# A change to a kernel

A Trainium2 kernel in raw Bass. Each change is traced through the code before it is run; then its result is given, and at the end why.

## The inputs

From the reference program:

~~~python
D_MODEL = 1024
BATCH = 1
SEQ = 256
DEPTH = 2
N_MIXERS = 3
NORM_EPS = 1e-6
ROPE_THETA = 500000.0
NEG_INF = -1e30
POS_OFFSET_MAX = 4096
DILATED_PAIRS = ((128, 1), (512, 4), (2048, 16))
A_GROUPS = len(DILATED_PAIRS)
A_HEAD_DIM = 128
A_HEADS = D_MODEL // A_HEAD_DIM
ROT_DIM = A_HEAD_DIM // 4
B_HEAD_DIM = 64
B_HEADS = D_MODEL // B_HEAD_DIM
B_DECAY_LORA = 64
B_ICLR_LORA = 64
B_GATE_LORA = 128
B_N_MU = 8
B_DECAY_SCALE = math.exp(-0.5)
B_GN_EPS = 64e-5
C_HEADS = D_MODEL // 64
C_Q_LORA = 384
C_KV_LORA = 128
C_NOPE = 64
C_ROPE = ROT_DIM
C_V = 64
Q_BLOCK = 128
D_FF = 2816
N_EXPERTS = 8
TOP_K = 2
D_FF_EXPERT = 3584
kernel_name = "hybrid_dilated_rwkv7_mla_moe_encoder"
~~~

The reference program's inputs, by name, type and shape:

~~~text
x: float32 [1, 256, 1024]
positions: int32 [1, 256]
ln_mix: float32 [2, 1024]
ln_ffn: float32 [2, 1024]
a_wqkv: float32 [1, 1024, 9216]
a_qk_norm: float32 [1, 2, 3, 128]
a_wo: float32 [1, 1024, 1024]
b_mu: float32 [1, 8, 1024]
b_wrkv: float32 [1, 3, 1024, 1024]
b_w0: float32 [1, 2, 1024]
b_w1: float32 [1, 2, 1024, 64]
b_w2: float32 [1, 2, 64, 1024]
b_a0: float32 [1, 2, 1024]
b_a1: float32 [1, 2, 1024, 64]
b_a2: float32 [1, 2, 64, 1024]
b_g1: float32 [1, 1024, 128]
b_g2: float32 [1, 128, 1024]
b_kk: float32 [1, 1024]
b_ka: float32 [1, 1024]
b_rk: float32 [1, 1024]
b_lnx: float32 [1, 2, 1024]
b_wo: float32 [1, 1024, 1024]
c_wa: float32 [0, 1024, 544]
c_qa_norm: float32 [0, 384]
c_kva_norm: float32 [0, 128]
c_wq_b: float32 [0, 384, 1536]
c_wkv_b: float32 [0, 128, 2048]
c_qk_norm: float32 [0, 2, 96]
c_wo: float32 [0, 1024, 1024]
f_w13: float32 [1, 1024, 5632]
f_w2: float32 [1, 2816, 1024]
m_router: float32 [1, 1024, 8]
m_w13: float32 [1, 8, 1024, 7168]
m_w2: float32 [1, 8, 3584, 1024]
~~~

## The kernel

This version passes the check below. Parts that the changes do not touch are left out, as marked.

~~~python
import math
from contextlib import ExitStack, contextmanager
import numpy as np
import concourse.bass as bass
from concourse import mybir
F32 = mybir.dt.float32
I32 = mybir.dt.int32
ALU = mybir.AluOpType
ACT = mybir.ActivationFunctionType
AX = mybir.AxisListType.X
P = 128
D = 1024
S = 256
T = S // P
KB = D // P
# ... lines 16 to 24 left out
RH = 64
RQ = 256
NQ = D // RQ
RHD = D // RH
LORA = 64
GN_EPS = 64e-5
# ... lines 31 to 75 left out
    first, last = (i < P // 2)[:, None].astype(np.float32), (i >= P // 2)[:, None].astype(np.float32)
# ... lines 77 to 79 left out
class Steps:
    def __init__(self, eng, sem):
        self.eng, self.sem, self.n, self.off = eng, sem, 0, 0
    def link(self, ins):
        self.n += 1
        ins.then_inc(self.sem, 1)
        self.eng.wait_ge(self.sem, self.off + self.n)
    @contextmanager
    def repeated(self, i, times, each):
        start, self.off = self.n, i * each
        yield
        assert self.n - start == each, f"links in a turn: {self.n - start}"
        self.n, self.off = start + each * times, 0
def expert_plan(first):
# ... lines 94 to 101 stand in the diff
    order, u = [], first
    pairs = -(-groups // 2)
    for p in range(pairs):
        for g in range(2 * p, min(2 * p + 2, groups)):
            order.append(("up", g, u)); u += 1
        if p:
            order.append(("down", p - 1, u)); u += 1
    order.append(("down", pairs - 1, u))
    return order
def build(nc, x_in, pos_in, const_in, mask_in, vec_in, rows_in, qk_rows, qk_cols, wqkv, awo, wrkv, w0, w1, w2, a0, a1, a2,
          g1, g2, bwo, fw13, fw2, router, mw13, mw2, out):
    ctx = ExitStack()
    with ctx:
        arena = ctx.enter_context(nc.sbuf_tensor("arena", [P, 53200], F32))
        ps = ctx.enter_context(nc.psum_tensor("ps", [P, 8, 512], F32))
        def sem(name):
            return ctx.enter_context(nc.semaphore(name))
        class Region:
            def __init__(self, at, end):
                self.at, self.end = at, end
            def take(self, *shape, parts=P):
                n = math.prod(shape)
                v = arena[0:parts, self.at:self.at + n]
                self.at += n
                assert self.at <= self.end, (self.at, self.end)
                if len(shape) > 1:
                    names = "abcd"[:len(shape)]
                    v = v.rearrange(f"p ({' '.join(names)}) -> p {' '.join(names)}",
                                    **{n: s for n, s in zip(names, shape)})
                return v
        fixed = Region(0, 53200)
        ring = [fixed.take(SLOT) for _ in range(R)]
        x = fixed.take(T, D)
        const = fixed.take(C_ALL)
        vec = fixed.take(96)
        qkc = fixed.take(6)
# ... lines 138 to 143 stand in the diff
            return const[:, C_TRI + n * P:C_TRI + (n + 1) * P]
        m = Region(union, 53200)
        hT = m.take(KB, S)
        qT = m.take(GROUPS, 4, S)
        kT = m.take(GROUPS, 4, S)
        v = m.take(T, GROUPS, 512)
        attn = m.take(T, D)
        oT = m.take(KB, S)
# ... lines 152 to 163 left out
        xn = m.take(T, D)
# ... lines 165 to 176 left out
        pick = m.take(2, T, P)
# ... lines 178 to 184 left out
        rkv = m.take(3, T, D)
        loraT = [m.take(S, parts=LORA + 1) for _ in range(4)]
        sgT = m.take(S)
        after_pre = m.at
        hR = m.take(KB, S)
        d_f = m.take(KB, S)
        d_b = m.take(KB, S)
        d_c = m.take(KB, S)
        mx = m.take(2, KB, S)
        lw1 = m.take(4, KB, LORA)
        lg1 = m.take(KB, P)
        m = Region(after_pre, 53200)
        lent0 = Region(0, SLOT)
        par_l, par_g, rows = [], [], []
# ... lines 199 to 202 left out
        gate = lent0.take(T, RQ)
        w_ = lent0.take(T, RQ)
        b_ = lent0.take(T, RQ)
        mixo = m.take(T, D)
        kkn = m.take(T, RQ)
        vq = m.take(T, RQ)
        half_power = m.take(8)
        y_sum = m.take(T, RQ)
        small = m.take(64)
        lent = Region(3 * SLOT, R * SLOT)
        def stream(m, lent):
# ... lines 214 to 228 left out
            for n in ("Mo", "G", "D2T"):
                o[n] = m.take(4, P)
            o["D"], o["D2"] = o["six"][:, 0], o["six"][:, 1]
            o["S0"] = m.take(4, RH)
            o["pm"] = m.take(2)
            return o
        st = [stream(m, lent), stream(m, lent)]
        m = Region(after_pre + 4 * RQ + RQ + 5 * RQ + T * D, 53200)
        moT = m.take(KB, S)
        slot_full = [sem(f"slot_full{i}") for i in range(R)]
        in_x, in_const, in_small, out_done = sem("in_x"), sem("in_const"), sem("in_small"), sem("out_done")
        dve_step, act_step, pool_step = sem("dve_step"), sem("act_step"), sem("pool_step")
        rms_ss, rms_ms, rms_rt, rms_xn, rms_tp, rms_h = (sem("rms_" + n) for n in ("ss", "ms", "rt", "xn", "tp", "h"))
        tables, qkgain = sem("tables"), sem("qkgain")
        proj_ready, proj_taken = sem("proj_ready"), sem("proj_taken")
        sq_ready, ms_ready, rt_ready, qn_ready, rope_ready = (sem(n) for n in ("sq_ready", "ms_ready", "rt_ready", "qn_ready", "rope_ready"))
        qkT_ps, qkT_sb = sem("qkT_ps"), sem("qkT_sb")
        sc_ps, masked, maxed, prob_rdy, pT_ps, pT_sb, o_ps, o_sb = (sem(n) for n in ("sc_ps", "masked", "maxed", "prob_rdy", "pT_ps", "pT_sb", "o_ps", "o_sb"))
        oT_ps, oT_sb = sem("oT_ps"), sem("oT_sb")
        wo_ps, x_done = sem("wo_ps"), sem("x_done")
        gu_ps, sg_sb, hid_sb, dn_ps, dn_taken = (sem(n) for n in ("gu_ps", "sg_sb", "hid_sb", "dn_ps", "dn_taken"))
        lg_ps, lg_sb, lg_ex = (sem(n) for n in ("lg_ps", "lg_sb", "lg_ex"))
        chosen_ok, place_ps, over_ok, zero_ok = (sem(n) for n in ("chosen_ok", "place_ps", "over_ok", "zero_ok"))
        pick_ok, pickT_ps, pickT_sb, picked_ps, picked_sb = (sem(n) for n in ("pick_ok", "pickT_ps", "pickT_sb", "picked_ps", "picked_sb"))
        up_ps, sge_sb, hide_sb, hidT_ps, hidT_sb, down_ps, y_sb, back_ps, back_sb = (
            sem(n) for n in ("up_ps", "sge_sb", "hide_sb", "hidT_ps", "hidT_sb", "down_ps", "result_sb", "back_ps", "back_sb"))
        experts_done = sem("experts_done")
        in_lora, d_ready, mix_ready, mix_ps, mix_sb, ones_ok = (sem(n) for n in ("in_lora", "d_ready", "mix_ready", "mix_ps", "mix_sb", "ones_ok"))
# ... lines 257 to 263 stand in the diff
        def turn(c, d, each=1):
            return c * (2 * each) + (d - 1) * each
        STAGES = ["za", "cum", "end", "tA", "tB", "X", "gm", "D2", "D2T", "D4", "D4T", "G2", "D8", "G3", "G4",
                  "E", "ET", "E2", "E2T", "E4T", "z0", "z1", "z2", "z3", "u", "y", "st"]
        stage = {n: Pair(n) for n in STAGES}
        ops_ok = [sem(f"ops_ok{d}") for d in range(2)]
        ke_ok = [sem(f"ke_ok{d}") for d in range(2)]
        g1_ok = [sem(f"g1_ok{d}") for d in range(2)]
        ex_ok = [sem(f"ex_ok{d}") for d in range(2)]
        in_router = sem("in_router")
        gate_sb, kk_ok, kd_ok, sum_ok = sem("gate_sb"), sem("kk_done"), sem("kd_done"), sem("sum_ok")
        bonus_ok = sem("bonus_ok")
        vq_ok, pad_ok = sem("vq_ok"), sem("pad_ok")
# ... lines 277 to 293 left out
        BWO0 = u0
# ... lines 295 to 299 left out
        def arrived(eng, u, rounds=0):
            eng.wait_ge(slot_full[u % R], rounds * 32 + (u // R + 1) * 32)
        def unit(u):
            return ring[u % R]
# ... lines 304 to 438 left out
        def _(pe):
            mm = pe.matmul
            def run(o, pairs, **kw):
                for n, (a, b) in enumerate(pairs):
                    last = mm(o, a, b, start=(n == 0), stop=(n == len(pairs) - 1))
                return last
# ... lines 445 to 452 left out
            def back_transposes(src, bank0, done, wait):
                pe.wait_ge(*wait)
                for b in range(4):
                    for f in range(2):
                        for t in range(T):
                            c = (2 * b + f) * P
                            last = pe.transpose(ps[:, bank0 + b, f * S + t * P:f * S + (t + 1) * P], src[:, t, c:c + P], ident)
                    last.then_inc(done, 1)
            def out_projection(n0, u0, srcT, ready):
                pe.wait_ge(*ready)
                for n in range(2):
                    arrived(pe, u0 + n)
                    w = unit(u0 + n).rearrange("p (k n) -> p k n", n=512)
                    for t in range(T):
                        run(ps[:, 2 * n + t, :], [(srcT[:, k, t * P:(t + 1) * P], w[:, k, :]) for k in range(KB)]).then_inc(wo_ps, 1)
            def ff_units(plan, src, gu0, dn0, rounds, off_gu, off_dn, taken, last_rows):
                for kind, n, u in plan:
# ... lines 470 to 482 left out
                    else:
                        rows = last_rows if (kind, n) == plan[-1][:2] else 512
# ... lines 485 to 498 left out
            pe.wait_ge(rms_h, 8)
            for hg in range(HG):
# ... lines 501 to 510 left out
                for j in range(18):
# ... lines 512 to 519 left out
                    run(ps[:, c % 2, :], [(hT[:, k, t * P:(t + 1) * P], w[:, k, :]) for k in range(KB)]).then_inc(proj_ready, 1)
# ... lines 521 to 524 left out
                def scores(j):
# ... lines 526 to 531 left out
                    run(ps[:, 4 + c % 2, S + P:512], [(qT[:, 2, h, q], kT[:, 2, h, q])]).then_inc(sc_ps, 1)
# ... lines 533 to 549 left out
            back_transposes(attn, 0, oT_ps, (o_sb, 16))
            out_projection(0, U_QKV, oT, (oT_sb, 4))
            rms_transposes(1, attn)
            pe.wait_ge(rms_h, 16)
            ff_units(plan0, hT, 0, 0, 0, 0, 0, (rms_h, 16), FF % 512)
            rms_transposes(2, mx.rearrange("p a k s -> p a (k s)")[:, :, 0:D])
            pe.wait_ge(in_lora, 80)
            for j in range(8):
# ... lines 558 to 564 stand in the diff
                else:
                    for n in range(2):
                        u = RKV0 + 2 * (j - 5) + n
                        arrived(pe, u)
                        w = unit(u).rearrange("p (k n) -> p k n", n=512)
                        for t in range(T):
# ... lines 571 to 573 left out
                            run(ps[:, 2 + c % 2, :], [(mx[:, j % 2, k, t * P:(t + 1) * P], w[:, k, :]) for k in range(KB)]).then_inc(rkv_ps, 1)
            pe.wait_ge(mix_sb, 5)
            pe.wait_ge(rkv_sb, 12)
            def head_turn(q, b2, i):
# ... lines 578 to 584 left out
                for d in range(2):
                    b = 4 * d
                    o = st[d]
                    pe.wait_ge(stage["za"].sb, turn(q + 1, d, 2))
# ... lines 589 to 597 left out
                for s in range(2):
                    k = q * 2 + (s + 1)
                    def need(d, name):
                        pe.wait_ge(stage[name].sb, turn(k, d))
# ... lines 602 to 607 left out
                    for d in range(2):
                        o, t, b = st[d], tile(d), 4 * d
                        pe.wait_ge(ops_ok[d], q * 4 + 4)
                        if s:
                            pe.wait_ge(stage["st"].sb, turn(q + 1, d, 4))
# ... lines 613 to 622 left out
                    for d in range(2):
                        o, b = st[d], 4 * d
                        need(d, "tA")
                        pe.wait_ge(stage["tB"].sb, turn(k, d, 2))
# ... lines 627 to 629 left out
                    for h in range(4):
                        for d in range(2):
                            o, b = st[d], 4 * d
                            bank = b + (3, 0, 1, 3)[h]
                            if h == 0 and s:
                                pe.wait_ge(stage["y"].sb, turn(k - 1, d))
                            if h == 3:
                                pe.wait_ge(stage["gm"].sb, q * 16 + (8 * s + d + 1))
                            ar = o["AR"][:, h // 2].rearrange("p a b -> p (a b)")
                            run(ps[:, bank, 0:2 * P], [(o["BK"][:, h, 0, :], ar)])
                            run(ps[:, bank, 2 * P:4 * P], [(o["BK"][:, h, 1, :], ar)]).then_inc(stage["gm"].ps, 1)
# ... lines 641 to 696 left out
                    for d in range(2):
                        o, t = st[d], tile(d)
                        need(d, "u")
                        if s and d == 0:
                            for t2 in range(T):
                                last = run(ps[:, 0, t2 * RQ:(t2 + 1) * RQ], [(sgT[:, t2 * P:(t2 + 1) * P], par_g[b2])])
                            last.then_inc(gate_ps, 1)
# ... lines 704 to 710 left out
                        if not s:
                            pe.wait_ge(ke_ok[d], q * 2 + 2)
                            for h in range(4):
                                pr, r = h // 2, slice(h % 2 * RH, h % 2 * RH + RH)
                                c = slice(h * RH, (h + 1) * RH)
                                last = run(ps[r, 4 * d, pr * RH:(pr + 1) * RH],
                                           [(o["ke"][:, c], value(t, h)), (o["be"][:, c], o["z"][1][:, c])])
                            last.then_inc(stage["st"].ps, 1)
                pe.wait_ge(gate_sb, q + 1)
                pe.wait_ge(stage["y"].sb, turn(q * 2 + 2, 1))
# ... lines 721 to 728 stand in the diff
            for t in range(T):
                last = run(ps[:, 4, t * EXPERTS:(t + 1) * EXPERTS], [(hT[:, k, t * P:(t + 1) * P], rw[:, k, :]) for k in range(KB)])
            last.then_inc(lg_ps, 1)
            pe.wait_ge(chosen_ok, 1)
            run(ps[:, 5, 0:EXPERTS], [(tri(US), chosen[:, 0, :])])
            run(ps[:, 5, EXPERTS:2 * EXPERTS], [(tri(US), chosen[:, 1, :]), (ones, chosen[:, 0, :])])
            run(ps[:, 5, 2 * EXPERTS:3 * EXPERTS], [(ones, chosen[:, 0, :]), (ones, chosen[:, 1, :])]).then_inc(place_ps, 1)
            pe.wait_ge(zero_ok, 1)
            def gather(c, b):
                pe.wait_ge(pick_ok, c * 2)
                if not isinstance(c, int):
                    pe.wait_ge(back_sb, c * 4 - 4)
# ... lines 741 to 753 stand in the diff
                for n in range(4):
                    t, h = n // 2, n % 2
                    if n >= 2:
                        pe.wait_ge(back_sb, c * 4 + (n - 5))
                    run(ps[:, (4, 7)[n % 2], :], [(pickT[:, b, t, :], yb[:, h * 512:(h + 1) * 512])]).then_inc(back_ps, 1)
            def expert(n, c, b, plan, landed, at_second=None, before_last=None):
                pe.wait_ge(picked_sb, c * 2)
                def hidden(g):
# ... lines 762 to 764 left out
                    for f in range(2):
                        at = g % 2 * 256 + f * P
                        last = pe.transpose(ps[:, 3, at:at + P], hid_e[:, g % 2, f * P:(f + 1) * P], ident)
                    last.then_inc(hidT_ps, 1)
# ... lines 769 to 776 stand in the diff
                        if g >= 3:
                            pe.wait_ge(hide_sb, n * GE + (g - 2))
                        run(ps[:, g % 3, :], [(picked[:, b, k, :], w[:, k, :]) for k in range(KB)]).then_inc(up_ps, 1)
# ... lines 780 to 783 left out
                    else:
                        w = unit(u).rearrange("p (k n) -> p k n", n=D)
# ... lines 786 to 788 left out
                        for h in range(2):
                            for k in range(4):
                                last = mm(ps[:, 5 + h, :], hidT[:, g % 2, k, :], w[:, k, h * 512:(h + 1) * 512],
# ... lines 792 to 802 stand in the diff
            with pe.Fori(0, OVER) as j:
                with pe.If(j < many):
                    def landed(u):
# ... lines 806 to 811 stand in the diff
        def _(act):
            steps = Steps(act, act_step)
            def rms_squares(n, junk):
                for t in range(T):
# ... lines 816 to 823 stand in the diff
                    if not (isinstance(off, int) and c < 2):
                        act.wait_ge(hid_sb, off + (c - 1))
                    act.activation(sg[:, c % 2, :], ps[:, c % 4, 0:S], ACT.Silu).then_inc(sg_sb, 1)
            act.wait_ge(in_x, 16)
            rms_squares(0, probs.rearrange("p a b -> p (a b)"))
            act.wait_ge(tables, 1)
            act.activation(cs[:, 1, :, 16:32], ang[:, 1], ACT.Sin).then_inc(tables, 1)
            act.activation(cs[:, 0, :, 0:16], ang[:, 2], ACT.Sin).then_inc(tables, 1)
            act.wait_ge(qkgain, 1)
            for hg in range(HG):
# ... lines 834 to 841 left out
                for j in range(18):
                    c = hg * 18 + j
                    if j // 2 % 3 < 2:
# ... lines 845 to 851 left out
                        act.activation(stat[:, b + 4:b + 8], stat[:, b:b + 4], ACT.Sqrt).then_inc(rt_ready, 1)
                    if j:
                        move(j - 1)
                for j in range(8):
# ... lines 856 to 858 left out
                    act.activation(probs[:, c % 2, :], probs[:, c % 2, :], ACT.Exp, bias=stat[:, b:b + 1],
                                   accum_out=stat[:, b + 1:b + 2]).then_inc(prob_rdy, 1)
                    act.wait_ge(pT_ps, c + 1)
                    act.activation(pT[:, c % 2].rearrange("p a b -> p (a b)"), ps[:, 6, :], ACT.Copy).then_inc(pT_sb, 1)
            for b in range(4):
                act.wait_ge(oT_ps, b + 1)
                for f in range(2):
                    last = act.activation(oT[:, 2 * b + f, :].rearrange("p (l q r) -> p r q l", q=4, r=4),
                                          ps[:, b, f * S:(f + 1) * S].rearrange("p (r q l) -> p r q l", r=4, q=4), ACT.Copy)
                last.then_inc(oT_sb, 1)
            act.wait_ge(x_done, 4)
            rms_squares(1, probs.rearrange("p a b -> p (a b)"))
            ff_gates(FF // 256, 0, 0)
            act.wait_ge(dn_taken, 4)
            rms_squares(2, d_f.rearrange("p k s -> p (k s)")[:, 0:D])
# ... lines 874 to 881 stand in the diff
                act.activation(rkv[:, c // 4, c % 2, (c // 2 % 2) * 512:(c // 2 % 2 + 1) * 512], ps[:, 2 + c % 2, :], ACT.Copy).then_inc(rkv_sb, 1)
            act.wait_ge(pad_ok, 4)
            def head_turn(q):
                for d in range(2):
                    o, b = st[d], 4 * d
                    act.wait_ge(stage["za"].ps, turn(q + 1, d))
                    for n, name in enumerate(("sig", "a")):
                        act.activation(o[name].rearrange("p t n -> p (t n)"), ps[:, b + n, :], ACT.Sigmoid).then_inc(stage["za"].sb, 1)
                for d in range(2):
                    o, b = st[d], 4 * d
                    act.wait_ge(stage["cum"].ps, turn(q + 1, d))
# ... lines 893 to 895 left out
                    act.wait_ge(stage["end"].ps, turn(q + 1, d))
                    act.activation(o["be"], ps[:, b, 0:RQ], ACT.Exp, scale=-DECAY).then_inc(ex_ok[d], 1)
                    act.activation(o["pm"], ps[:, b, RQ:RQ + 2], ACT.Exp, scale=-DECAY).then_inc(ex_ok[d], 1)
                for s in range(2):
                    k = q * 2 + (s + 1)
                    def out_of(d, name, bank, dst, width=512):
                        act.wait_ge(stage[name].ps, turn(k, d))
                        act.activation(dst, ps[:, 4 * d + bank, 0:width], ACT.Copy).then_inc(stage[name].sb, 1)
                    for d in range(2):
                        out_of(d, "tA", 0, st[d]["AR"].rearrange("p a b c -> p (a b c)"))
                        act.wait_ge(stage["tB"].ps, turn(k, d))
                        for f in range(2):
                            r = slice(f * RH, f * RH + RH)
                            act.activation(st[d]["BK"][r, f::2].rearrange("p a b c -> p a (b c)"),
                                           ps[r, 4 * d + 1, :].rearrange("p (a n) -> p a n", a=2), ACT.Copy).then_inc(stage["tB"].sb, 1)
# ... lines 911 to 918 left out
                act.wait_ge(gate_ps, q + 1)
                act.wait_ge(head_done, q + 1)
                act.activation(gate.rearrange("p t n -> p (t n)"), ps[:, 0, :], ACT.Copy).then_inc(gate_sb, 1)
# ... lines 922 to 924 left out
            for b in range(4):
                act.wait_ge(oT_ps, 5 + b)
                act.activation(moT[:, 2 * b:2 * b + 2, :].rearrange("p a s -> p (a s)"), ps[:, b, :], ACT.Copy).then_inc(oT_sb, 1)
            act.wait_ge(x_done, 8)
# ... lines 929 to 931 left out
            def pickT_out(c, b):
                act.wait_ge(pickT_ps, c)
                act.activation(pickT[:, b].rearrange("p t n -> p (t n)"), ps[:, 4, 0:S], ACT.Copy).then_inc(pickT_sb, 1)
            def expert(n, before_last=None):
                def hidT_out(g):
                    act.wait_ge(hidT_ps, n * GE + (g + 1))
                    act.activation(hidT[:, g // 2 % 2, g % 2 * 2:g % 2 * 2 + 2, :].rearrange("p a b -> p (a b)"),
                                   ps[:, 3, g % 2 * 256:g % 2 * 256 + 256], ACT.Copy).then_inc(hidT_sb, 1)
# ... lines 940 to 950 left out
                act.activation(yb[:, 0:512], ps[:, 5, :], ACT.Copy).then_inc(y_sb, 1)
# ... lines 952 to 963 left out
        def _(dve):
            steps = Steps(dve, dve_step)
            link = steps.link
            def attend(hg, j, c):
# ... lines 968 to 970 left out
                link(dve.reciprocal(stat[:, b + 1:b + 2], stat[:, b + 1:b + 2]))
                dve.wait_ge(o_ps, c + 1)
                col = hg * 512 + h * HEAD
                dve.tensor_scalar(attn[:, t, col:col + HEAD], ps[:, 7, 0:HEAD], stat[:, b + 1:b + 2], None, ALU.mult).then_inc(o_sb, 1)
            def rms_rest(n, xn, gain, dst, permuted=False):
# ... lines 976 to 982 stand in the diff
                    dve.wait_ge(rms_tp, 4 * n + b + 1)
                    for f in range(2):
                        k = 2 * b + f
                        o, src = dst[:, k, :], ps[:, b, f * S:(f + 1) * S]
                        if permuted:
                            o = o.rearrange("p (r q l) -> p l q r", r=4, q=4)
                            src = src.rearrange("p (l q r) -> p l q r", q=4, r=4)
                        dve.tensor_scalar(o, src, vec[:, gain * KB + k:gain * KB + k + 1], None, ALU.mult).then_inc(rms_h, 1)
            def ff_products(groups, gu0, off, hid_of):
                for c in range(gu0, gu0 + 2 * groups):
# ... lines 993 to 997 left out
                    dve.tensor_tensor(hid[:, n // 4 % 2, n % 4, :], sg[:, c % 2, :], ps[:, c % 4, S:2 * S], ALU.mult).then_inc(hid_sb, 1)
# ... lines 999 to 1001 left out
            dve.wait_ge(in_small, 80)
# ... lines 1003 to 1023 left out
            dve.memset(stat[:, 60:61], 0.0).then_inc(tables, 1)
            rms_rest(0, attn, 0, hT, permuted=True)
            dve.wait_ge(tables, 3)
            dve.tensor_copy(cs[:, 0, :, 16:32], cs[:, 0, :, 0:16]).then_inc(tables, 1)
            dve.tensor_scalar(cs[:, 1, :, 0:16], cs[:, 1, :, 16:32], -1.0, None, ALU.mult).then_inc(tables, 1)
            for hg in range(HG):
                for j in range(18):
                    c, kind, g, t = hg * 18 + j, j // 2 % 3, j // 6, j % 2
                    if kind < 2:
# ... lines 1033 to 1036 left out
                        dve.tensor_scalar(stat[:, b:b + 4], stat[:, b:b + 4], 1.0 / HEAD, EPS, ALU.mult, ALU.add).then_inc(ms_ready, 1)
# ... lines 1038 to 1041 left out
                        dve.tensor_tensor(qn[:, n % 2], ps[:, c % 2, :].rearrange("p (h d) -> p h d", h=4),
                                          stat[:, b + 4:b + 8].unsqueeze(2).broadcast_to([P, 4, HEAD]), ALU.mult).then_inc(proj_taken, 1)
# ... lines 1044 to 1046 left out
                for j in range(8):
# ... lines 1048 to 1052 left out
                    dve.scalar_tensor_tensor(probs[:, c % 2, :], ps[:, 4 + c % 2, :], HEAD ** -0.5,
                                             amask[:, t, :], ALU.mult, ALU.add).then_inc(masked, 1)
                    dve.wait_ge(masked, c + 1)
                    link(dve.reduce_max(stat[:, b:b + 1], probs[:, c % 2, :], AX))
                    dve.tensor_scalar(stat[:, b:b + 1], stat[:, b:b + 1], -1.0, None, ALU.mult).then_inc(maxed, 1)
# ... lines 1058 to 1069 stand in the diff
            dve.wait_ge(dn_ps, DN0)
            for t in range(T):
                for h in range(2):
                    c = slice(h * 512, (h + 1) * 512)
                    dve.tensor_tensor(x[:, t, c], x[:, t, c], ps[:, 4 + 2 * t + h, :], ALU.add).then_inc(dn_taken, 1)
            dve.wait_ge(dn_taken, 4)
            rms_rest(2, mx.rearrange("p a k s -> p a (k s)")[:, :, 0:D], 1, hR)
# ... lines 1077 to 1092 stand in the diff
                    dve.wait_ge(rkv_ps, 4)
                for k in range(KB):
                    dve.scalar_tensor_tensor(mx[:, j % 2, k, :], src[:, k, :], vec[:, 32 + mu * KB + k:33 + mu * KB + k], hR[:, k, :],
                                             ALU.mult, ALU.add).then_inc(mix_ready, 1)
# ... lines 1097 to 1099 left out
            def head_turn(q, b2, i):
                if True:
# ... lines 1102 to 1106 left out
                    dve.wait_ge(sum_ok, q + 1)
                    for d in range(2):
                        o = st[d]
                        dve.wait_ge(stage["za"].sb, turn(q + 1, d, 2))
                        link(dve.scalar_tensor_tensor(o["kd"], o["a"], -1.0, row[1], ALU.add, ALU.mult))
                        dve.scalar_tensor_tensor(o["kd"], o["kd"], 1.0, k_, ALU.add, ALU.mult).then_inc(kd_ok, 1)
# ... lines 1113 to 1124 left out
                    for s in range(2):
                        k = q * 2 + (s + 1)
                        def bank(d, n, width=512):
                            return ps[:, 4 * d + n, 0:width]
                        def ready(d, name):
                            dve.wait_ge(stage[name].ps, turn(k, d))
# ... lines 1131 to 1134 left out
                        for d in range(2):
                            o = st[d]
                            ready(d, "X")
                            dve.tensor_tensor(o["D"], four(bank(d, 2)), over((L16, U16)[d]), ALU.mult).then_inc(stage["X"].sb, 1)
                            dve.tensor_tensor(o["Mo"], four(bank(d, 2)), over((LOFF, UOFF)[d]), ALU.mult).then_inc(stage["X"].sb, 1)
                        for h in range(4):
                            for d in range(2):
# ... lines 1142 to 1148 left out
                                dve.tensor_tensor(o["gm"][:, h, 1::2, :], b[:, 1::2], incl.unsqueeze(1).broadcast_to([P, 2, P]), ALU.mult).then_inc(stage["gm"].sb, 1)
                        for d in range(2):
                            o = st[d]
                            dve.wait_ge(stage["gm"].sb, q * 16 + (8 * s + d + 7))
                            dve.tensor_tensor(o["G"], o["DT"], ident.unsqueeze(1).broadcast_to([P, 4, P]), ALU.add).then_inc(g1_ok[d], 1)
                        before = g1_ok
                        for name, b in (("G2", 0), ("G3", 2), ("G4", 3)):
                            for d in range(2):
# ... lines 1157 to 1160 left out
                                else:
                                    dve.wait_ge(stage[before].sb, turn(k, d))
                                dve.tensor_tensor(o["G"], four(bank(d, b)), o["G"], ALU.add).then_inc(stage[name].sb, 1)
                            before = name
                        for name, b, src, dst, before in (("z2", 3, 1, 2, "z1"), ("z3", 1, 2, 0, "z2"), ("u", 2, 0, 1, "z3")):
                            for d in range(2):
                                o = st[d]
                                ready(d, name)
                                dve.wait_ge(stage[before].sb, turn(k, d))
                                dve.tensor_tensor(o["z"][dst], bank(d, b, RQ), o["z"][src], ALU.add).then_inc(stage[name].sb, 1)
                        for d in range(2):
# ... lines 1172 to 1174 left out
                            if s:
                                dve.wait_ge(stage["y"].sb, turn(q * 2 + 1, 1 - d))
                                dve.tensor_tensor(y_sum[:, t, :], bank(d, 3, RQ), y_sum[:, t, :], ALU.add).then_inc(stage["y"].sb, 1)
                            else:
                                dve.wait_ge(head_done, q + 1)
                                dve.tensor_copy(y_sum[:, t, :], bank(d, 3, RQ)).then_inc(stage["y"].sb, 1)
                                dve.wait_ge(stage["st"].ps, turn(q + 1, d))
                                for h in range(4):
                                    pr, r = h // 2, slice(h % 2 * RH, h % 2 * RH + RH)
                                    dve.tensor_scalar(o["S0"][r, h, :], ps[r, 4 * d, pr * RH:(pr + 1) * RH], o["pm"][r, pr:pr + 1], None, ALU.mult).then_inc(stage["st"].sb, 1)
            with dve.Fori(0, NQ // 2) as i:
# ... lines 1186 to 1193 stand in the diff
            link(dve.tensor_copy(logits, ps[:, 4, 0:2 * EXPERTS].rearrange("p (t e) -> p t e", t=T)))
            other = logits.unsqueeze(2).broadcast_to([P, T, EXPERTS, EXPERTS])
            own = logits.unsqueeze(3).broadcast_to([P, T, EXPERTS, EXPERTS])
            tie = const[:, C_TIE:C_TIE + 64].rearrange("p (a b) -> p a b", a=8)
# ... lines 1198 to 1208 left out
            dve.memset(yb[:, 512:D], 0.0).then_inc(y_sb, 1)
# ... lines 1210 to 1212 left out
            dve.tensor_tensor(logits, logits, top.unsqueeze(2).broadcast_to([P, T, EXPERTS]), ALU.subtract).then_inc(lg_sb, 1)
# ... lines 1214 to 1232 left out
            def choose(c, b, where):
                if not isinstance(c, int):
                    dve.wait_ge(picked_ps, c * 2 - 2)
                for t in range(T):
                    dve.tensor_scalar(pick[:, b, t, :], const[:, C_ROW:C_ROW + P], where(t), None, ALU.is_equal).then_inc(pick_ok, 1)
            def picked_out(c, b):
                for half, bank in ((0, 7), (1, 4)):
                    dve.wait_ge(picked_ps, c * 2 + (half - 1))
# ... lines 1241 to 1243 left out
            def add_back(c, weight):
                for n in range(4):
# ... lines 1246 to 1248 left out
                    dve.scalar_tensor_tensor(x[:, t, cols], ps[:, (4, 7)[n % 2], :], weight(t), x[:, t, cols], ALU.mult, ALU.add).then_inc(back_sb, 1)
            def expert(n, at_second=None, before_last=None):
# ... lines 1251 to 1260 left out
                dve.tensor_copy(yb[:, 512:D], ps[:, 6, :]).then_inc(y_sb, 1)
# ... lines 1262 to 1274 left out
                    choose(c, 0, lambda t: place2[:, t, bass.ds(e, 1)])
                    picked_out(c, 0)
                    expert(j + EXPERTS)
                    add_back(c, lambda t: comb[:, t, bass.ds(e + 1, 1)])
# ... lines 1279 to 1292 stand in the diff
                    if kind == 2:
                        continue
                    n = hg * 12 + g * 4 + j % 6
# ... lines 1296 to 1298 left out
                    def along(r):
                        return r.unsqueeze(1).broadcast_to([P, 4, r.shape[-1]])
                    link(pool.tensor_tensor(a, q, along(qkr[:, kind * 3 + g, :]), ALU.mult))
                    pool.tensor_tensor(b1, a, along(cs[:, 0, t, :]), ALU.mult)
# ... lines 1303 to 1308 stand in the diff
                pool.memset(st[d]["S0"], 0.0).then_inc(pad_ok, 1)
            def heads(a):
                return a.rearrange("p t (h n) -> p t h n", n=RH)
            def per_head(n):
                return small[:, n:n + 8].rearrange("p (t h) -> p t h", t=T)
            def spread(n):
                return per_head(n).unsqueeze(3).broadcast_to([P, T, 4, RH])
# ... lines 1316 to 1321 left out
            pool.memset(small, 0.0).then_inc(head_done, 1)
            pool.memset(half_power, -0.5).then_inc(sum_ok, 1)
            pool.wait_ge(sum_ok, 1)
            pool.wait_ge(rkv_sb, 12)
            def unit_kk(q):
# ... lines 1327 to 1336 left out
                pool.tensor_tensor(heads(kkn), heads(kkn), spread(8), ALU.mult).then_inc(kk_ok, 1)
                pool.wait_ge(kk_ok, q + 1)
            unit_kk(0)
            for q in range(NQ):
# ... lines 1341 to 1343 left out
                pool.tensor_tensor(b_, st[0]["kd"], st[1]["kd"], ALU.add).then_inc(bonus_ok, 1)
                pool.wait_ge(bonus_ok, q + 1)
                link(pool.tensor_tensor(b_, b_, rkv[:, 0, :, qs], ALU.mult))
                link(pool.tensor_tensor(b_, b_, row[2], ALU.mult))
                add_up(40, b_)
                for d in range(2):
                    pool.wait_ge(ke_ok[d], 2 * q + 2)
                pool.tensor_tensor(heads(b_), heads(rkv[:, 2, :, qs]), spread(40), ALU.mult).then_inc(sum_ok, 1)
# ... lines 1352 to 1357 stand in the diff
                link(pool.tensor_copy(w_, y))
                add_up(16, w_)
                link(pool.tensor_scalar(small[:, 16:24], small[:, 16:24], 1.0 / RH, None, ALU.mult))
                link(pool.tensor_tensor(heads(y), heads(y), spread(16), ALU.subtract))
                link(pool.tensor_tensor(w_, y, y, ALU.mult))
                add_up(24, w_)
                link(pool.tensor_scalar(small[:, 24:32], small[:, 24:32], 1.0 / RH, GN_EPS, ALU.mult, ALU.add))
                link(pool.tensor_tensor(small[:, 32:40], small[:, 24:32], half_power, ALU.pow))
                link(pool.tensor_tensor(heads(y), heads(y), spread(32), ALU.mult))
                link(pool.tensor_tensor(y, y, row[3], ALU.mult))
                link(pool.tensor_tensor(y, y, row[4], ALU.add))
                link(pool.tensor_tensor(y, y, b_, ALU.add))
# ... lines 1370 to 1376 stand in the diff
    from concourse.bass_utils import run_bass_kernel_spmd
    a = {n: np.asarray(v) for n, v in inputs.items()}
    def by_feature(v):
        return v.reshape(-1, KB, P).transpose(2, 0, 1).reshape(P, -1)
# ... lines 1381 to 1402 left out
~~~

## The check

Each version is built for the chip and then run in the instruction-level simulator with its race detector on. The run must end, and the outputs must be finite and agree with the reference within bounds. A version can fail by a data race, a semaphore race, a deadlock, NaN or inf, wrong values, a read of memory that it has not written, or a refusal by the build. The simulator fills memory that was never written with NaN and refuses most reads of bytes that still belong to an earlier tile.

## Change 1, to the kernel above

~~~diff
--- before.py
+++ after.py
@@ -94,8 +94,8 @@
     order, u = [], first
     for g in range(GE):
         order.append(("up", g, u)); u += 1
-        if g >= 2 and g % 2 == 0:
-            order.append(("down", g // 2 - 1, u)); u += 1
+        if g >= 3 and g % 2:
+            order.append(("down", (g - 3) // 2, u)); u += 1
     order.append(("down", GE // 2 - 1, u))
     return order
 def ff_plan(groups, first):
@@ -138,6 +138,7 @@
         qkr = fixed.take(6, ROT)
         pos_i = fixed.take(T).bitcast(I32)
         stat = fixed.take(64)
+        minus_half = fixed.take(2)
         union = fixed.at
         ident = const[:, C_ID:C_ID + P]
         def tri(n):
@@ -257,7 +258,7 @@
         rkv_ps, rkv_sb = sem("rkv_ps"), sem("rkv_sb")
         head_done = sem("head_done")
         in_par = [sem("in_par0"), sem("in_par1")]
-        gate_ps = sem("gate_ps")
+        gate_ps, gn_ms, gn_rt, db_ready = (sem(n) for n in ("gate_ps", "gn_ms", "gn_rt", "db_ready"))
         class Pair:
             def __init__(self, name):
                 self.ps, self.sb = sem(name + "_ps"), sem(name + "_sb")
@@ -558,7 +559,7 @@
                 pe.wait_ge(mix_ready, (j + 1) * KB)
                 if j < 5:
                     m_rows = LORA if j < 4 else P
-                    w = lw1[:, j] if j < 4 else lg1
+                    w = lw1[:, (0, 2, 1, 3)[j]] if j < 4 else lg1
                     if j >= 2:
                         pe.wait_ge(mix_sb, j - 1)
                     run(ps[0:m_rows, j % 2, 0:S], [(w[:, k, :], mx[:, j % 2, k, :]) for k in range(KB)]).then_inc(mix_ps, 1)
@@ -721,8 +722,28 @@
             with pe.Fori(0, NQ // 2) as i:
                 for b2 in range(2):
                     head_turn(i * 2 + b2, b2, i)
-            back_transposes(mixo, 0, oT_ps, (head_done, NQ + 1))
-            out_projection(1, BWO0, moT, (oT_sb, 8))
+            def mix_transposes(b):
+                for f in range(2):
+                    for t in range(T):
+                        c = (2 * b + f) * P
+                        last = pe.transpose(ps[:, b, f * S + t * P:f * S + (t + 1) * P], mixo[:, t, c:c + P], ident)
+                last.then_inc(oT_ps, 1)
+            w = [unit(BWO0 + n).rearrange("p (k n) -> p k n", n=512) for n in range(2)]
+            for n in range(2):
+                arrived(pe, BWO0 + n)
+            for b in range(4):
+                if b in (0, 3):
+                    pe.wait_ge(head_done, NQ + b // 3)
+                mix_transposes(b)
+                for b in ((b - 1,) if b in (1, 2) else (2, 3) if b == 3 else ()):
+                    pe.wait_ge(oT_sb, 5 + b)
+                    for n in range(2):
+                        for t in range(T):
+                            for k in (2 * b, 2 * b + 1):
+                                last = mm(ps[:, 4 + 2 * n + t, :], moT[:, k, t * P:(t + 1) * P], w[n][:, k, :],
+                                          start=(k == 0), stop=(k == KB - 1))
+                            if b == 3:
+                                last.then_inc(wo_ps, 1)
             rms_transposes(3, xn)
             pe.wait_ge(rms_h, 32)
             pe.wait_ge(in_router, 16)
@@ -741,13 +762,14 @@
                 for t in range(T):
                     last = pe.transpose(ps[:, 4, t * P:(t + 1) * P], pick[:, b, t, :], ident)
                 last.then_inc(pickT_ps, 1)
-                for half, bank in ((0, 7), (1, 4)):
-                    if half:
-                        pe.wait_ge(pickT_sb, c)
-                    for k in range(4):
-                        f = (4 * half + k) * P
-                        last = run(ps[:, bank, k * P:(k + 1) * P], [(xn[:, t, f:f + P], pick[:, b, t, :]) for t in range(T)])
-                    last.then_inc(picked_ps, 1)
+                gather_half(c, b, 0)
+            def gather_half(c, b, half):
+                if half:
+                    pe.wait_ge(pickT_sb, c)
+                for k in range(4):
+                    f = (4 * half + k) * P
+                    last = run(ps[:, (7, 4)[half], k * P:(k + 1) * P], [(xn[:, t, f:f + P], pick[:, b, t, :]) for t in range(T)])
+                last.then_inc(picked_ps, 1)
             def scatter(c, b):
                 pe.wait_ge(y_sb, c * 2)
                 pe.wait_ge(picked_sb, c * 2)
@@ -769,8 +791,10 @@
                 for kind, g, u in plan:
                     if kind == "down" and g == GE // 2 - 1:
                         if before_last:
-                            before_last()
+                            before_last[0]()
                         hidden(GE - 1)
+                        if before_last:
+                            before_last[1]()
                     landed(u)
                     if kind == "up":
                         w = unit(u).rearrange("p (k n) -> p k n", n=512)
@@ -792,11 +816,12 @@
                                           start=(g == 0 and k == 0), stop=(g == GE // 2 - 1 and k == 3), skip_group_check=True)
                         last.then_inc(down_ps, 1)
             gather(1, 0)
+            gather_half(1, 0, 1)
             with pe.Fori(0, EXPERTS // 2) as i:
                 for e in range(2):
                     n = i * 2 + e
                     expert(n, n + 1, e, plans[e], lambda u: arrived(pe, u, i * (2 * U_EXPERT // R)),
-                           lambda: scatter(n + 1, 1 - e), lambda: gather(n + 2, 1 - e))
+                           lambda: scatter(n + 1, 1 - e), (lambda: gather(n + 2, 1 - e), lambda: gather_half(n + 2, 1 - e, 1)))
             scatter(EXPERTS + 1, 1)
             pe.wait_ge(over_ok, 1)
             many = pe.value_load(over_i[0:1, 0:1], min_val=0, max_val=OVER)
@@ -806,6 +831,7 @@
                         pe.wait_ge(slot_full[u % R], j * (32 * over_uses[u % R]) + 32 * (uses[u % R] + u // R + 1))
                     n = j + EXPERTS
                     gather(n + 2, 0)
+                    gather_half(n + 2, 0, 1)
                     expert(n, n + 2, 0, over_plan, landed)
                     scatter(n + 2, 0)
         @block.scalar
@@ -816,8 +842,6 @@
                     if t:
                         act.wait_ge(rms_ss, n * T + t)
                     act.activation(junk, x[:, t, :], ACT.Square, accum_out=stat[:, 4 * n + t:4 * n + t + 1]).then_inc(rms_ss, 1)
-                act.wait_ge(rms_ms, n + 1)
-                act.activation(stat[:, 4 * n + 2:4 * n + 4], stat[:, 4 * n:4 * n + 2], ACT.Sqrt).then_inc(rms_rt, 1)
             def ff_gates(groups, gu0, off):
                 for c in range(gu0, gu0 + 2 * groups):
                     act.wait_ge(gu_ps, off + (c + 1))
@@ -874,8 +898,8 @@
             for j in range(5):
                 act.wait_ge(mix_ps, j + 1)
                 m_rows = LORA if j < 4 else P
-                dst = loraT[j][0:LORA, :] if j < 4 else sgT
-                f = (ACT.Tanh, ACT.Tanh, ACT.Copy, ACT.Copy, ACT.Sigmoid)[j]
+                dst = loraT[(0, 2, 1, 3)[j]][0:LORA, :] if j < 4 else sgT
+                f = (ACT.Tanh, ACT.Copy, ACT.Tanh, ACT.Copy, ACT.Sigmoid)[j]
                 act.activation(dst, ps[0:m_rows, j % 2, 0:S], f).then_inc(mix_sb, 1)
             for c in range(12):
                 act.wait_ge(rkv_ps, c + 1)
@@ -976,7 +1000,6 @@
                 dve.wait_ge(rms_ss, n * T + T)
                 dve.tensor_scalar(stat[:, 4 * n:4 * n + 2], stat[:, 4 * n:4 * n + 2], 1.0 / D, EPS, ALU.mult, ALU.add).then_inc(rms_ms, 1)
                 dve.wait_ge(rms_rt, n + 1)
-                link(dve.reciprocal(stat[:, 4 * n + 2:4 * n + 4], stat[:, 4 * n + 2:4 * n + 4]))
                 for t in range(T):
                     dve.tensor_scalar(xn[:, t, :], x[:, t, :], stat[:, 4 * n + 2 + t:4 * n + 3 + t], None, ALU.mult).then_inc(rms_xn, 1)
                 for b in range(4):
@@ -1058,12 +1081,12 @@
                     if j:
                         attend(hg, j - 1, c - 1)
                 attend(hg, 7, hg * 8 + 7)
-            def add_to_x(n0):
+            def add_to_x(n0, bank0):
                 for n in range(4):
                     h, t = n // 2, n % 2
                     dve.wait_ge(wo_ps, n0 + n + 1)
-                    dve.tensor_tensor(x[:, t, h * 512:(h + 1) * 512], x[:, t, h * 512:(h + 1) * 512], ps[:, n, :], ALU.add).then_inc(x_done, 1)
-            add_to_x(0)
+                    dve.tensor_tensor(x[:, t, h * 512:(h + 1) * 512], x[:, t, h * 512:(h + 1) * 512], ps[:, bank0 + n, :], ALU.add).then_inc(x_done, 1)
+            add_to_x(0, 0)
             dve.wait_ge(x_done, 4)
             rms_rest(1, attn, 2, hT)
             ff_products(FF // 256, 0, 0, 0)
@@ -1077,16 +1100,17 @@
             dve.wait_ge(rms_h, 24)
             dve.tensor_tensor(d_f[:, :, 1:S], hR[:, :, 0:S - 1], hR[:, :, 1:S], ALU.subtract).then_inc(d_ready, 1)
             dve.tensor_scalar(d_f[:, :, 0:1], hR[:, :, 0:1], -1.0, None, ALU.mult).then_inc(d_ready, 1)
-            dve.tensor_tensor(d_b[:, :, 0:S - 1], hR[:, :, 1:S], hR[:, :, 0:S - 1], ALU.subtract).then_inc(d_ready, 1)
-            dve.tensor_scalar(d_b[:, :, S - 1:S], hR[:, :, S - 1:S], -1.0, None, ALU.mult).then_inc(d_ready, 1)
-            dve.wait_ge(d_ready, 4)
-            dve.tensor_tensor(d_c, d_f, d_b, ALU.add).then_inc(d_ready, 1)
-            dve.wait_ge(d_ready, 5)
-            dve.tensor_scalar(d_c, d_c, 0.5, None, ALU.mult).then_inc(d_ready, 1)
             for j in range(4):
                 dve.memset(loraT[j][LORA:LORA + 1, :], 1.0).then_inc(ones_ok, 1)
-            dve.wait_ge(d_ready, 6)
-            for j, (mu, src) in enumerate(((4, d_f), (5, d_b), (6, d_f), (7, d_b), (3, d_c), (0, d_c), (1, d_c), (2, d_c))):
+            dve.wait_ge(d_ready, 2)
+            for j, (mu, src) in enumerate(((4, d_f), (6, d_f), (5, d_b), (7, d_b), (3, d_c), (0, d_c), (1, d_c), (2, d_c))):
+                if j == 2:
+                    dve.wait_ge(db_ready, 2)
+                if j == 4:
+                    dve.tensor_tensor(d_c, d_f, d_b, ALU.add).then_inc(d_ready, 1)
+                    dve.wait_ge(d_ready, 3)
+                    dve.tensor_scalar(d_c, d_c, 0.5, None, ALU.mult).then_inc(d_ready, 1)
+                    dve.wait_ge(d_ready, 4)
                 if j == 2 or j == 3 or j == 4 or j == 5 or j == 6:
                     dve.wait_ge(mix_ps, j - 1)
                 elif j == 7:
@@ -1186,8 +1210,31 @@
                 with steps.repeated(i, NQ // 2, LINKS):
                     for b2 in range(2):
                         head_turn(i * 2 + b2, b2, i)
-            dve.wait_ge(head_done, NQ + 1)
-            add_to_x(4)
+            q, y = NQ - 1, y_sum
+            last_row = [rows[q % 2][:, n, :].unsqueeze(1).broadcast_to([P, T, RQ]) for n in range(5)]
+            def heads(a):
+                return a.rearrange("p t (h n) -> p t h n", n=RH)
+            def per_head(n):
+                return small[:, n:n + 8].rearrange("p (t h) -> p t h", t=T)
+            def spread(n):
+                return per_head(n).unsqueeze(3).broadcast_to([P, T, 4, RH])
+            dve.wait_ge(head_done, NQ)
+            dve.wait_ge(sum_ok, NQ + 1)
+            dve.wait_ge(stage["y"].sb, turn(2 * NQ, 1))
+            link(dve.tensor_reduce(per_head(16), heads(y), AX, ALU.add))
+            link(dve.tensor_scalar(small[:, 16:24], small[:, 16:24], 1.0 / RH, None, ALU.mult))
+            link(dve.tensor_tensor(heads(y), heads(y), spread(16), ALU.subtract))
+            link(dve.tensor_tensor(w_, y, y, ALU.mult))
+            link(dve.tensor_reduce(per_head(24), heads(w_), AX, ALU.add))
+            dve.tensor_scalar(small[:, 24:32], small[:, 24:32], 1.0 / RH, GN_EPS, ALU.mult, ALU.add).then_inc(gn_ms, 1)
+            dve.wait_ge(gn_rt, 1)
+            link(dve.tensor_tensor(heads(y), heads(y), spread(32), ALU.mult))
+            link(dve.tensor_tensor(y, y, last_row[3], ALU.mult))
+            link(dve.tensor_tensor(y, y, last_row[4], ALU.add))
+            link(dve.tensor_tensor(y, y, b_, ALU.add))
+            dve.wait_ge(gate_sb, NQ)
+            dve.tensor_tensor(mixo[:, :, q * RQ:(q + 1) * RQ], y, gate, ALU.mult).then_inc(head_done, 1)
+            add_to_x(4, 4)
             dve.wait_ge(x_done, 8)
             rms_rest(3, xn, 3, hT)
             dve.wait_ge(lg_ps, 1)
@@ -1279,14 +1326,19 @@
             dve.memset(over_f, 0.0).then_inc(experts_done, 1)
         @block.gpsimd
         def _(pool):
-            pool.wait_ge(tables, 5)
-            pool.wait_ge(in_small, 80)
             n_step = 0
             def link(ins):
                 nonlocal n_step
                 n_step += 1
                 ins.then_inc(pool_step, 1)
                 pool.wait_ge(pool_step, n_step)
+            def rms_power(n):
+                pool.wait_ge(rms_ms, n + 1)
+                pool.tensor_tensor(stat[:, 4 * n + 2:4 * n + 4], stat[:, 4 * n:4 * n + 2], minus_half, ALU.pow).then_inc(rms_rt, 1)
+            link(pool.memset(minus_half, -0.5))
+            rms_power(0)
+            pool.wait_ge(tables, 5)
+            pool.wait_ge(in_small, 80)
             for hg in range(HG):
                 for j in range(18):
                     c, kind, g, t = hg * 18 + j, j // 2 % 3, j // 6, j % 2
@@ -1303,6 +1355,11 @@
                     pool.tensor_tensor(b2[:, :, 0:16], a[:, :, 16:32], along(cs[:, 1, t, 0:16]), ALU.mult)
                     link(pool.tensor_tensor(b2[:, :, 16:32], a[:, :, 0:16], along(cs[:, 1, t, 16:32]), ALU.mult))
                     pool.tensor_tensor(q, b1, b2, ALU.add).then_inc(rope_ready, 1)
+            rms_power(1)
+            rms_power(2)
+            pool.wait_ge(rms_h, 24)
+            pool.tensor_tensor(d_b[:, :, 0:S - 1], hR[:, :, 1:S], hR[:, :, 0:S - 1], ALU.subtract).then_inc(db_ready, 1)
+            pool.tensor_scalar(d_b[:, :, S - 1:S], hR[:, :, S - 1:S], -1.0, None, ALU.mult).then_inc(db_ready, 1)
             pool.wait_ge(rkv_ps, 12)
             for d in range(2):
                 pool.memset(st[d]["BK"], 0.0).then_inc(pad_ok, 1)
@@ -1352,6 +1409,10 @@
                 pool.wait_ge(sum_ok, q + 2)
                 if q + 1 < NQ:
                     unit_kk(q + 1)
+                else:
+                    pool.wait_ge(gn_ms, 1)
+                    pool.tensor_tensor(small[:, 32:40], small[:, 24:32], half_power, ALU.pow).then_inc(gn_rt, 1)
+                    break
                 for d in range(2):
                     pool.wait_ge(stage["y"].sb, turn(2 * q + 2, d))
                 y = y_sum
@@ -1370,7 +1431,9 @@
                 pool.wait_ge(gate_sb, q + 1)
                 pool.tensor_tensor(mixo[:, :, qs], y, gate, ALU.mult).then_inc(head_done, 1)
                 pool.wait_ge(head_done, q + 2)
+            pool.wait_ge(head_done, NQ + 1)
             pool.dma_start(rw, router.rearrange("(k p) n -> p k n", p=P)).then_inc(in_router, 16)
+            rms_power(3)
 LINKS = 8
 def kernel(**inputs):
     import concourse.bacc as bacc
~~~

### Trace

1. The hunks in order.
 - `expert_plan`: the down units move one up group later.
 - `minus_half = fixed.take(2)`, so `union` shifts by 8 bytes.
 - New semaphores `gn_ms`, `gn_rt`, `db_ready`.
 - LoRA order on PE (`lw1`), ACT (`loraT`, function) and DVE (`mu`, `src`).
 - Second-mixer output projection: `mix_transposes` in banks 0-3, accumulation in banks 4-7, waits on `head_done`, `oT_sb`.
 - `gather` split; half 1 goes after `hidden(GE - 1)`.
 - RMS Sqrt (ACT) and reciprocal (DVE) become Pool `rms_power`.
 - `add_to_x(n0, bank0)`.
 - `d_b` moves to Pool; `d_c` is formed at j == 4.
 - The last head quarter's normalisation moves from Pool to DVE, on `y_sum`, `small`, `w_`, `b_`, `gate`, `mixo`.
 - Pool leaves its loop by `break`, then waits `head_done` NQ + 1.

2. Plan. GE = 3584/256 = 14. Old: down 0 after up 2, down 5 after up 12, then down 6. New: g = 3 gives down 0, g = 5 gives 1, g = 13 gives (13-3)//2 = 5, then down 6. There are 7 downs and 21 units as before. `hidT` has two pair slots, `g // 2 % 2`; group 4 reuses slot 0 and down 0 precedes up 4. The loader's lines are left out. Nothing printed breaks.

3. LoRA order. Trip j = 1 takes mu 6 with `d_f`, weights `lw1[:, 2]`, output `loraT[2]`, Copy. Trip j = 2 takes mu 5 with `d_b`, `lw1[:, 1]`, `loraT[1]`, Tanh. Trips 0, 3 and 4 are unchanged. All three engines agree.

4. Is `d_b` written before it is read? Pool waits `rms_h` 24 (three rounds of 8, so `hR` is complete) and makes two increments of `db_ready`; DVE waits 2 at j == 2, before the first `d_b` read. `d_ready` now reaches 2 from `d_f`, 3 after the add and 4 after the scale, each waited for. Ordered.

5. `rms_power`. `minus_half` is [P, 2], written under a link before `rms_power(0)`. Both operands are SBUF, legal for GpSimd, and `ALU.pow` through `pool.tensor_tensor` already stands for `half_power`. DVE increments `rms_ms`, Pool answers on `rms_rt`, DVE waits n + 1. Calls 0 to 3 sit where Pool is free of waits on later DVE work: call 0 precedes `tables` 5, and DVE finishes `rms_rest(0)` before its last two `tables` increments. No cycle shows. `Steps` counts links as they are issued, so the missing reciprocal link matters nowhere.

6. `head_done` counts. The memset of `small` gives 1; Pool quarters 0, 1, 2 give 4 = NQ; the DVE product gives 5 = NQ + 1. PE waits NQ + b // 3: 4 for b = 0, 5 for b = 3. Block b transposes columns 256b to 256b + 255 of `mixo`, exactly quarter b, so blocks 0-2 read finished columns. The inner `for b` shadows the outer name, but its tuple is built first and the outer iterator reassigns b: trips 1, 2, 3 project 0, 1 and (2, 3).

7. Banks. Before the projection PE has waited `gate_sb` NQ (ACT has emptied bank 0) and `stage["y"].sb` at turn(8, 1) = 16 (DVE has emptied banks 3 and 7, with its earlier reads behind). Banks 4 + 2n + t each hold one group with start at k = 0 and stop at k = 7. By the Trainium skill's PSUM page a `first_mm` clears bits only within its own bank and quadrants, so four open groups in four banks do not disturb one another. `add_to_x(4, 4)` reads those banks in the order `wo_ps` counts them. This closes.

8. Starting blocks 0-2 early also lets ACT write `moT` early: `act.wait_ge(oT_ps, 5 + b)` then `moT[:, 2 * b:2 * b + 2, :]`. Where does `moT` lie? `m = Region(after_pre + 4 * RQ + RQ + 5 * RQ + T * D, 53200)`, that is after_pre + 2560 + 2048 columns. The quarter buffers come from a Region at `after_pre`: parameters (lines 199 to 202, left out), then `mixo` (2048), `kkn` (512), `vq` (512), `half_power` (8), `y_sum` (512), `small` (64). The terms 4RQ + RQ + 5RQ name one set of `par_l`, `par_g`, `rows`, so `moT` starts where `mixo` ends. A second set in the same Region would push `mixo` to after_pre + 5120 and put `moT` across `mixo` itself. The second set fits slot 0: `gate`, `w_`, `b_` use 1536 and 2560 more makes 4096 = 8 × 512, one unit.

9. Offsets from the start of `moT`: `kkn` 0-511, `vq` 512-1023, `half_power` 1024-1031, `y_sum` 1032-1543, `small` 1544-1607. ACT's copies: b = 0 writes 0-511, b = 1 writes 512-1023, b = 2 writes 1024-1535, b = 3 writes 1536-2047. So b = 2 covers all of `half_power` and 504 of the 512 columns of `y_sum`.

10. Is that copy ordered after the last uses of `y_sum` and `half_power`? Before the change PE waited `head_done` NQ + 1 ahead of every transpose, and that count followed the last product. Now `oT_ps` 7 needs only block 2's transposes, which need `head_done` 4, `gate_sb` 4, `y.sb` 16, the BWO arrivals and `oT_sb` 5. DVE starts its tail from `head_done` 4, `sum_ok` 5 and `y.sb` 16, then runs ten linked operations around a Pool `pow`, reading and writing `y_sum` until `dve.tensor_tensor(mixo..., y, gate, ALU.mult).then_inc(head_done, 1)`. Pool reads `half_power` after `gn_ms`. Neither `gn_ms`, `gn_rt` nor count 5 of `head_done` is waited on by ACT or PE before block 2's copy in the printed lines. The overview page of the skill says engines run in parallel and are ordered only by semaphores, so the ACT write and the DVE accesses to the same bytes are unordered.

11. The b = 3 copy follows `head_done` 5, so `small` and the tail of `y_sum` are safe there. Blocks 0 and 1 fall on `kkn` and `vq`, which the printed tail does not touch.

12. Gather split: the ACT and DVE lines that pair with half 1 are partly left out. Half 1 still waits `pickT_sb`, and `picked_ps` counts 2 per gather. Whatever holds there comes after the projection.

13. Weighing: the expected failure is ACT's `moT` copy for b = 2 meeting DVE's work on `y_sum` and Pool's read of `half_power`, unordered on every schedule. Wrong numbers could follow, but the race detector should name the overlap first. What remains uncertain is the left-out placement of the parameter buffers, which the base of `moT` nearly fixes.

Verdict before the run: it fails with a data race (chance of passing: 6 in 100).

### Result

The version failed with a data race.

~~~text
RaceCondition: Single-core race (core 0)
WRITE(arena) without proper synchronization with prior op READ(arena) which is Pool instruction #291, but this WRITE is only synchronized with Pool instructions through #280.
Prior Instruction I-8672 :  PL TensorTensor wait:S[gn_ms]>=1 out=[dt.float32@arena_set+42468:[[53200, 128], [1, 8]]] in=[dt.float32@arena_set+42460:[[53200, 128], [1, 8]], dt.float32@arena_set+41916:[[53200, 128], [1, 8]]] op=AluOpType.pow  update:S[gn_rt]++1
Current Instruction I-5887 : ACT Activation wait:S[oT_ps]>=7 out=[dt.float32@arena_set+41916:[[53200, 128], [1, 512]]] in=[dt.float32@ps_set+1024:[[4096, 128], [1, 512]], 0, 1, 0] func=ActivationFunctionType.Copy  update:S[oT_sb]++1
~~~

## Trying a fix

Steps 9 and 10 found it: ACT's copy on `oT_ps` 7 writes from 41916, `half_power`, which Pool's `pow` #291 reads; the copy is ordered only through #280. Block 2's copy must follow `head_done` NQ + 1, which also covers DVE's `y_sum` work.

~~~diff
--- before.py
+++ after.py
@@ -949,4 +949,6 @@
             for b in range(4):
                 act.wait_ge(oT_ps, 5 + b)
+                if b == 2:
+                    act.wait_ge(head_done, NQ + 1)
                 act.activation(moT[:, 2 * b:2 * b + 2, :].rearrange("p a s -> p (a s)"), ps[:, b, :], ACT.Copy).then_inc(oT_sb, 1)
             act.wait_ge(x_done, 8)
~~~

Pool's `pow` precedes `gn_rt`, DVE's later work on `y_sum` follows it, and the final product raises `head_done` to 5, so the copy now follows every such access. No cycle arises: DVE's tail needs nothing from block 2, and PE projects block 2 only after `head_done` 5 anyway. The early work on blocks 0 and 1 stays. The main risk is a hidden fault in the split gather, whose DVE and ACT partners are partly left out. Chance of passing: 80 in 100.

The patched version passed the check.

The pass bears out the cause and shows that no later fault stops the check. It does not prove the split gather alone, and the patched version was not run on a chip. The patch cures the fault: the copy now follows the accesses it would overwrite. It gives up the overlap of ACT's block 2 copy with the last quarter. PE's wait before block 2's transposes would be another place.

## Why change 1 failed

Engines run in parallel unless a semaphore orders them, as the message shows and the overview page of the Trainium skill states. Before the change `back_transposes(mixo, 0, oT_ps, (head_done, NQ + 1))` held every transpose of this mixer until after the last product. On a chip an early copy could replace the exponents or `y_sum`, so harm is possible there (not run).

The trace in hindsight. The forecast of the trace was right. Steps 8 to 10 decided it: the place of `moT`, the columns that each copy covers, and the early `oT_ps` 7. The message confirms the inferred base, since the write starts 1024 columns into `moT`, and `small[:, 24:32]` at 42460 puts `small` at 42436, which is 520 columns later (8 + 512).

Step 10 is false in "ten linked operations": five stand before `gn_ms` and four after `gn_rt`, nine in all.

Step 8 rested on the left-out placement of the parameter buffers, now settled by the addresses. Steps 2 and 12 rest partly on left-out lines; the patched version passed with those parts unchanged.

To carry over. When a wait is moved earlier so that a copy can start sooner, work out by address which buffers the copy's destination overlays, and check that every engine's last use of them is still ordered before it.
